# Two-layer transformer block: modulated norms, gated FFNs, attention and retention mixer

A Trainium2 kernel in Tile, and a series of changes to it. Each change is traced through the code, then its result is given.

For each of two layers the kernel runs a gated FFN, a mixer (windowed attention with sinks plus decayed retention) and a second FFN on a residual `h` that stays in SBUF. Most fp32 matmul operands are split into `float32r` high and low parts, TensorE sums their products in eight one-bank `ps` tiles, and ScalarE and VectorE evacuate them. Weights stream through `raw`, all but `ada_w` on into `whi` and `wlo`, while generators held in `Filler` objects interleave the modulation matmuls and projections with other work. Post-norm gate rows go through DRAM tiles in `gdram` and are broadcast to all partitions. The framework derives every semaphore from tile accesses, and a tile waits for a free slot of its tag before its first write.

## The inputs

The reference program's inputs, by name, type and shape:

~~~text
x: float32 [1, 256, 1024]
c: float32 [1, 1024]
ctx: float32 [1, 256, 1024]
c_ctx: float32 [1024]
ada_w: float32 [2, 1024, 9216]
ada_b: float32 [2, 9216]
norm_pre: float32 [2, 3, 1024]
norm_post: float32 [2, 3, 1024]
ffn1_wi: float32 [2, 1024, 5632]
ffn1_wo: float32 [2, 2816, 1024]
ffn2_wi: float32 [2, 1024, 5632]
ffn2_wo: float32 [2, 2816, 1024]
w_in: float32 [2, 1024, 2304]
w_out: float32 [2, 1024, 1024]
attn_sink: float32 [2, 8]
ret_decay_fwd: float32 [2, 4]
ret_decay_bwd: float32 [2, 4]
ret_gn: float32 [2, 512]
~~~

## The kernel

This version passes the check below.

~~~python
from contextlib import ExitStack
import concourse.bass as bass
import concourse.tile as tile
from concourse import mybir
from concourse._compat import with_exitstack
from concourse.masks import make_identity
F32 = mybir.dt.float32
R = mybir.dt.float32r
AF = mybir.ActivationFunctionType
ALU = mybir.AluOpType
AX = mybir.AxisListType
P = 128
L = 2
D = 1024
KT = 8
NFF = 22
TOK = 512
LAT = 256
NMOD = 9
RMS_EPS = 1e-6
GN_EPS = 1e-5
NEG = -1e30
@with_exitstack
def hybrid_kernel(ctx: ExitStack, tc: tile.TileContext, A: dict, out: bass.AP):
    nc = tc.nc
    pool = lambda name, bufs, **kw: ctx.enter_context(tc.tile_pool(name=name, bufs=bufs, **kw))
    const = pool("const", 1)
    wp = pool("w", 1)
    act = pool("act", 1)
    t2 = pool("t2", 1)
    ps_p = pool("ps", 8, space=bass.MemoryType.PSUM)
    dram = pool("dram", 1, space=bass.MemoryType.DRAM)
    def psum(shape, name="ps"):
        return ps_p.tile(shape, F32, tag="ps", name=name)
    def t2k(shape, dt=F32, name="t"):
        return t2.tile(shape, dt, tag="t2k", name=name, bufs=24)
    def t4k(shape, dt=F32, name="u"):
        return t2.tile(shape, dt, tag="t4k", name=name, bufs=6)
    def small(shape, name, bufs=4):
        return t2.tile(shape, F32, tag=name, name=name, bufs=bufs)
    ident = const.tile([P, P], F32, name="ident")
    make_identity(nc, ident)
    identr = const.tile([P, P], R, name="identr")
    nc.vector.tensor_copy(identr, ident)
    mhalf = const.tile([P, 4], F32, name="mhalf")
    nc.vector.memset(mhalf, -0.5)
    perm = const.tile([P, 2, P], F32, name="perm")
    trir = const.tile([P, 2, P], R, name="trir")
    gpre = const.tile([P, L, 3, KT], F32, name="gpre")
    rope = const.tile([P, 4, 256], F32, name="rope")
    edge = const.tile([P, 384], F32, name="edge")
    negsink = const.tile([P, L, 8], F32, name="negsink")
    sink = const.tile([P, L, 8], F32, name="sink")
    lg = const.tile([P, L, 2, 4], F32, name="lg")
    lgk = const.tile([P, 4, L, 2, 4], F32, name="lgk")
    shT = const.tile([P, 3, KT, 2], F32, name="shT")
    scT = const.tile([P, 3, KT, 2], F32, name="scT")
    ctile = const.tile([P, KT, 32], F32, name="ctile")
    vz = [const.tile([P, 2, 320], R, name=f"vz{t}") for t in range(4)]
    for v in vz:
        nc.gpsimd.memset(v.bitcast(F32), 0.0)
    h = act.tile([P, 4, D], F32, name="h")
    c_in = small([P, KT, 2], "c_in", 1)
    nc.sync.dma_start(c_in, A["cT"])
    nc.vector.memset(ctile, 0.0)
    nc.scalar.activation(ctile[:, :, 0:2], c_in, AF.Silu)
    for t in range(4):
        nc.gpsimd.dma_start(h[:, t, :], A["tok"][t])
    nc.gpsimd.dma_start(gpre, A["gpre"])
    nc.gpsimd.dma_start(perm, A["perm"])
    tri = t2k([P, 2, P], name="tri")
    nc.gpsimd.dma_start(tri, A["tri"])
    nc.gpsimd.dma_start(sink, A["sink"])
    nc.gpsimd.dma_start(rope, A["rope"])
    nc.gpsimd.dma_start(edge, A["edge"])
    nc.vector.tensor_copy(trir, tri)
    nc.vector.tensor_scalar_mul(negsink, sink, -1.0)
    dec = small([P, 16], "dec", 1)
    nc.gpsimd.dma_start(dec, A["decay"])
    eb = small([P, 16], "eb", 1)
    nc.vector.memset(eb, 2.718281828459045)
    na = small([P, 16], "na", 1)
    nc.vector.tensor_scalar_mul(na, dec, -1.0)
    nc.vector.tensor_tensor(out=na, in0=na, in1=dec, op=ALU.min)
    z = small([P, 16], "z", 1)
    nc.gpsimd.tensor_tensor(out=z, in0=eb, in1=na, op=ALU.pow)
    w = small([P, 16], "wz", 1)
    nc.vector.tensor_scalar_add(w, z, 2.0)
    nc.vector.reciprocal(w, w)
    nc.vector.tensor_mul(w, w, z)
    w2 = small([P, 16], "w2", 1)
    nc.vector.tensor_mul(w2, w, w)
    acc = small([P, 16], "accz", 1)
    nc.vector.tensor_scalar(out=acc, in0=w2, scalar1=1.0 / 19, scalar2=1.0 / 17, op0=ALU.mult, op1=ALU.add)
    for n in (15, 13, 11, 9, 7, 5, 3, 1):
        nc.vector.tensor_mul(acc, acc, w2)
        nc.vector.tensor_scalar_add(acc, acc, 1.0 / n)
    nc.vector.tensor_mul(acc, acc, w)
    nc.vector.tensor_scalar_mul(acc, acc, 2.0)
    nc.vector.tensor_scalar_min(dec, dec, 0.0)
    lgf = lg.rearrange("p l d h -> p (l d h)")
    nc.vector.tensor_sub(lgf, dec, acc)
    for n, v in enumerate((-1.0, 128.0, 256.0, 384.0)):
        nc.vector.tensor_scalar_mul(lgk[:, n].rearrange("p l d h -> p (l d h)"), lgf, v)
    def load_raw(src, shape):
        raw = wp.tile([P, 1024], F32, tag="raw", name="raw", bufs=5)
        n = shape[0] * shape[1]
        nc.sync.dma_start(raw[:, :n], src)
        return raw[:, :n].rearrange("p (a b) -> p a b", a=shape[0])
    def load_w(src, shape):
        raw = load_raw(src, shape)
        hi = wp.tile([P, shape[0], shape[1]], R, tag="whi", name="whi", bufs=3)
        lo = wp.tile([P, shape[0], shape[1]], R, tag="wlo", name="wlo", bufs=3)
        nc.scalar.activation(hi, raw, AF.Copy)
        nc.vector.tensor_sub(lo, raw, hi.bitcast(F32))
        return hi, lo
    def mm3(ps, shi, slo, mhi, mlo, first, last):
        nc.tensor.matmul(ps, lhsT=shi, rhs=mhi, start=first, stop=False)
        nc.tensor.matmul(ps, lhsT=shi, rhs=mlo, start=False, stop=False)
        nc.tensor.matmul(ps, lhsT=slo, rhs=mhi, start=False, stop=last)
    gdram = {}
    def ada_steps(l, m):
        ps = psum([P, 256], "ps_ada")
        for k in range(KT):
            wr = load_raw(A["ada_w"][l, m, k], (1, D))
            for j in range(4):
                nc.tensor.matmul(ps[32 * j:32 * j + 32, :], lhsT=ctile[:, k, :],
                                 rhs=wr[:, 0, 256 * j:256 * j + 256], start=(k == 0), stop=(k == KT - 1))
            yield
        ab = small([P, 256], "ab", 1)
        nc.gpsimd.dma_start(ab, A["ada_b"][l, m])
        mod = small([P, 256], "mod", 1)
        nc.vector.tensor_add(mod, ps, ab)
        sub, kind = divmod(m, 3)
        if kind == 2:
            gp = small([P, 256], "ab", 1)
            nc.gpsimd.dma_start(gp, A["gpost"][l, sub])
            nc.vector.scalar_tensor_tensor(out=mod, in0=mod, scalar=(1.0 if sub == 1 else 0.5), in1=gp,
                                           op0=ALU.mult, op1=ALU.mult)
            gd = dram.tile([P, 256], F32, name=f"gd{l}{m}", tag=f"gd{l}{m}")
            nc.gpsimd.dma_start(gd, mod)
            gdram[l, sub] = gd
        else:
            pt = psum([P, 2, P], "ps_mt")
            for c2 in range(2):
                nc.tensor.transpose(pt[:, c2, :], mod[:, 128 * c2:128 * c2 + 128], ident)
            dst = shT if kind == 0 else scT
            for s in range(2):
                v = pt.rearrange("p c (j r) -> p j c r", r=32)[:, :, :, s]
                o = dst[:, sub, :, s].rearrange("p (j c) -> p j c", c=2)
                if kind == 0:
                    nc.vector.tensor_copy(o, v)
                else:
                    g = gpre[:, l, sub, :].rearrange("p (j c) -> p j c", c=2)
                    nc.vector.scalar_tensor_tensor(out=o, in0=v, scalar=1.0, in1=g, op0=ALU.add, op1=ALU.mult)
        yield
    class Filler:
        def __init__(self):
            self.todo = []
        def add(self, l, ms):
            self.todo += [ada_steps(l, m) for m in ms]
        def step(self, n=1):
            while self.todo and n > 0:
                try:
                    next(self.todo[0])
                    n -= 1
                except StopIteration:
                    self.todo.pop(0)
        def drain(self):
            self.step(10 ** 6)
    ada = Filler()
    def gate_tiles(l, sub, streams):
        gt = act.tile([P, 2, 4, 256], F32, tag="gm", name="gate")
        rows = gdram[l, sub].rearrange("(j r) c -> r j c", r=32)
        for s in range(streams):
            nc.sync.dma_start(gt[:, s], rows[s:s + 1].to_broadcast([P, 4, 256]))
        return [gt[:, s].rearrange("p j c -> p (j c)") for s in range(streams)]
    def rstd_of(ss, n, eps, name="rstd", scale=1.0 / D):
        r = small([P, n], name, 6)
        nc.vector.tensor_scalar(out=r, in0=ss, scalar1=scale, scalar2=eps, op0=ALU.mult, op1=ALU.add)
        nc.gpsimd.tensor_tensor(out=r, in0=r, in1=mhalf[:, :n], op=ALU.pow)
        return r
    def pre_norm(l, sub, streams):
        uhi = act.tile([P, KT, TOK], R, tag="uhi", name="uhi")
        ulo = act.tile([P, KT, TOK], R, tag="ulo", name="ulo")
        for s in range(streams):
            xn = []
            for t in (2 * s, 2 * s + 1):
                x = t4k([P, D], name="xn")
                ss = small([P, 1], "ss", 6)
                nc.scalar.activation(x, h[:, t, :], AF.Square, accum_out=ss)
                r = rstd_of(ss, 1, RMS_EPS)
                nc.vector.tensor_scalar_mul(x, h[:, t, :], r)
                xn.append(x)
            for k2 in range(0, KT, 2):
                pt = psum([P, 2, 256], "ps_tr")
                for k in (0, 1):
                    for i in (0, 1):
                        nc.tensor.transpose(pt[:, k, 128 * i:128 * i + 128],
                                            xn[i][:, 128 * (k2 + k):128 * (k2 + k) + 128], ident)
                uf = t2k([P, 2, 256], name="uf")
                cols = slice(256 * s, 256 * s + 256)
                for k in (0, 1):
                    sc, sh = scT[:, sub, k2 + k, s:s + 1], shT[:, sub, k2 + k, s:s + 1]
                    nc.scalar.activation(uf[:, k, :], pt[:, k, :], AF.Identity, scale=sc, bias=sh)
                nc.vector.tensor_copy(uhi[:, k2:k2 + 2, cols], uf)
                nc.vector.tensor_sub(ulo[:, k2:k2 + 2, cols], uf, uhi[:, k2:k2 + 2, cols].bitcast(F32))
        return uhi, ulo
    def post_half(y, gates, t, half):
        junk = small([P, 512], "junk", 1)
        ss = small([P, 1], "ssy", 12)
        nc.scalar.activation(junk, y, AF.Square, accum_out=ss)
        x = t2k([P, 512], name="x")
        nc.vector.tensor_mul(x, y, gates[t // 2][:, 512 * half:512 * half + 512])
        return ss, x
    def post_norm(parts, t):
        st = small([P, 1], "ssum", 6)
        nc.vector.tensor_add(st, parts[0][0], parts[1][0])
        r = rstd_of(st, 1, RMS_EPS)
        for i in (0, 1):
            hh = h[:, t, 512 * i:512 * i + 512]
            nc.vector.scalar_tensor_tensor(out=hh, in0=parts[i][1], scalar=r, in1=hh, op0=ALU.mult, op1=ALU.add)
    def ffn(l, name, sub, streams, nfill):
        n = LAT * streams
        nt = n // P
        uhi, ulo = pre_norm(l, sub, streams)
        wi, wo = A[name + "_wi"], A[name + "_wo"]
        g = []
        for f in range(NFF):
            w4 = [load_w(wi[l, 2 * f + ab], (KT, P)) for ab in range(2)]
            gf = t2k([P, n], name="g")
            spans = [(LAT * s, LAT * s + LAT) for s in range(streams)] if f == 0 else [(0, n)]
            for c0, c1 in spans:
                ps = [psum([P, c1 - c0], "ps_up") for _ in range(2)]
                order = [(k, ab) for k in range(KT) for ab in range(2)] if f == 0 else \
                        [(k, ab) for ab in range(2) for k in range(KT)]
                for k, ab in order:
                    hi, lo = w4[ab]
                    mm3(ps[ab], hi[:, k, :], lo[:, k, :], uhi[:, k, c0:c1], ulo[:, k, c0:c1], k == 0, k == KT - 1)
                nc.scalar.activation(gf[:, c0:c1], ps[0], AF.Silu)
                nc.vector.tensor_mul(gf[:, c0:c1], gf[:, c0:c1], ps[1])
            g.append(gf)
            ada.step(nfill * (f + 1) // NFF - nfill * f // NFF)
        gates = gate_tiles(l, sub, streams)
        parts = [[None, None] for _ in range(nt)]
        for half in range(2):
            ys = [psum([P, 512], "ps_dn") for _ in range(nt)]
            def prep(c):
                hi, lo = load_w(wo[l, half, :, 1024 * c:1024 * c + 1024], (2, 512))
                ghi = t4k([P, 2, n], R, name="ghi")
                glo = t4k([P, 2, n], R, name="glo")
                for i in (0, 1):
                    nc.scalar.activation(ghi[:, i, :], g[2 * c + i], AF.Copy)
                    nc.vector.tensor_sub(glo[:, i, :], g[2 * c + i], ghi[:, i, :].bitcast(F32))
                return hi, lo, ghi, glo
            def mm(c, w4, t):
                hi, lo, ghi, glo = w4
                for i in (0, 1):
                    f = 2 * c + i
                    cs = slice(128 * t, 128 * t + 128)
                    nc.tensor.matmul(ys[t], lhsT=ghi[:, i, cs], rhs=hi[:, i, :], start=(f == 0), stop=False)
                    nc.tensor.matmul(ys[t], lhsT=glo[:, i, cs], rhs=hi[:, i, :], start=False, stop=False)
                    nc.tensor.matmul(ys[t], lhsT=ghi[:, i, cs], rhs=lo[:, i, :], start=False, stop=(f == NFF - 1))
            n_c = NFF // 2
            for c in range(n_c - 2):
                w4 = prep(c)
                for t in range(nt):
                    mm(c, w4, t)
            tail = [(c, prep(c)) for c in (n_c - 2, n_c - 1)]
            for t in range(nt):
                for c, w4 in tail:
                    mm(c, w4, t)
                parts[t][half] = post_half(ys[t], gates, t, half)
                if half:
                    post_norm(parts[t], t)
    def mixer(l, last):
        streams = 1 if last else 2
        nq = LAT * streams
        nt = nq // P
        uhi, ulo = pre_norm(l, 1, 2)
        gn = t2.tile([P, 512], F32, tag="gn", name="gn", bufs=1)
        nc.gpsimd.dma_start(gn, A["gn"][:, l, :])
        fill = Filler()
        def proj_T(ct, n, done):
            hi, lo = load_w(A["w_in"][l, ct], (KT, P))
            ps = psum([P, n], "ps_pj")
            for k in range(KT):
                mm3(ps, hi[:, k, :], lo[:, k, :], uhi[:, k, :n], ulo[:, k, :n], k == 0, k == KT - 1)
                if k % 2:
                    yield
            done(ps)
        def proj_tok(c0, n_t, done):
            pss = [psum([P, 512], "ps_pk") for _ in range(n_t)]
            for c in range(4):
                hi, lo = load_w(A["w_in_t"][l, c0, c], (2, 512))
                for t in range(n_t):
                    for i in (0, 1):
                        k = 2 * c + i
                        cs = slice(128 * t, 128 * t + 128)
                        nc.tensor.matmul(pss[t], lhsT=uhi[:, k, cs], rhs=hi[:, i, :], start=(k == 0), stop=False)
                        nc.tensor.matmul(pss[t], lhsT=ulo[:, k, cs], rhs=hi[:, i, :], start=False, stop=False)
                        nc.tensor.matmul(pss[t], lhsT=uhi[:, k, cs], rhs=lo[:, i, :], start=False, stop=(k == KT - 1))
                    yield
            done(pss)
        def roped(ps, n, which, scale=1.0):
            qf = t2k([P, n], name="qf")
            nc.scalar.activation(qf, ps, AF.Copy, scale=scale)
            pp = psum([P, LAT], "ps_pm")
            nc.tensor.matmul(pp, lhsT=perm[:, which, :], rhs=qf[:, :LAT], start=True, stop=True)
            tmp = t2k([P, LAT], name="rt")
            nc.vector.tensor_mul(tmp, pp, rope[:, 2 * which + 1, :])
            nc.vector.tensor_mul(qf[:, :LAT], qf[:, :LAT], rope[:, 2 * which, :])
            nc.vector.tensor_add(qf[:, :LAT], qf[:, :LAT], tmp)
            return qf
        def hi_over_lo(qf, n):
            qe = t2k([P, n], R, name="qe")
            qo = t2k([P, n], R, name="qo")
            nc.scalar.activation(qe[0:64], qf[0:64], AF.Copy)
            nc.vector.tensor_sub(qe[64:128], qf[0:64], qe[0:64].bitcast(F32))
            nc.scalar.activation(qo[64:128], qf[64:128], AF.Copy)
            nc.scalar.activation(qo[0:64], qo[64:128].bitcast(F32), AF.Copy)
            nc.vector.tensor_sub(qo[64:128], qf[64:128], qo[64:128].bitcast(F32))
            return [qe, qo]
        def twice(qf, n):
            r = []
            for par in range(2):
                a, b = 64 * par, 64 * (1 - par)
                zh = t2k([P, n], R, name="zh")
                zl = t2k([P, n], R, name="zl")
                nc.scalar.activation(zh[a:a + 64], qf[a:a + 64], AF.Copy)
                nc.vector.tensor_sub(zl[a:a + 64], qf[a:a + 64], zh[a:a + 64].bitcast(F32))
                nc.scalar.activation(zh[b:b + 64], zh[a:a + 64].bitcast(F32), AF.Copy)
                nc.vector.tensor_copy(zl[b:b + 64], zl[a:a + 64].bitcast(F32))
                r.append((zh, zl))
            return r
        kst, qst = [], []
        def values(ps):
            vf = t2k([P, TOK], name="vf")
            nc.vector.tensor_copy(vf, ps)
            vt = psum([P, 4, P], "ps_vt")
            for t in range(4):
                nc.tensor.transpose(vt[:, t, :], vf[:, 128 * t:128 * t + 128], ident)
                src = vt[:, t, :].rearrange("p (g d) -> p g d", g=2)
                v = vz[t][:, :, 64:320].rearrange("p w (g c) -> p w g c", g=2)
                nc.scalar.activation(v[:, 0, :, 0:64], src, AF.Copy)
                nc.vector.tensor_sub(v[:, 1, :, 0:64], src, v[:, 0, :, 0:64].bitcast(F32))
        mixA = act.tile([P, 4, nq], F32, tag="gm", name="mixA")
        pT = {}
        def scores(g, qt, hh):
            hd = 4 * g + hh
            k0 = 0 if qt < 2 else LAT
            nk = TOK - k0
            qs = slice(128 * qt, 128 * qt + 128)
            ps = psum([P, nk], "ps_sc")
            nc.tensor.matmul(ps, lhsT=qst[hd][:, qs], rhs=kst[g][0][:, k0:], start=True, stop=False)
            nc.tensor.matmul(ps, lhsT=qst[hd][:, qs], rhs=kst[g][1][:, k0:], start=False, stop=(qt >= 2))
            if qt < 2:
                c0 = 128 * (1 - qt)
                nc.tensor.matmul(ps[:, c0:c0 + 128], lhsT=identr, rhs=trir[:, qt, :], start=False, stop=True)
            mx = small([P, 1], "mx", 6)
            nc.vector.tensor_reduce(out=mx, in_=ps, op=ALU.max, axis=AX.X)
            nc.vector.tensor_scalar(out=mx, in0=mx, scalar1=-0.125, scalar2=negsink[:, l, hd:hd + 1],
                                    op0=ALU.mult, op1=ALU.min)
            p = t2k([P, nk], name="p")
            den = small([P, 2], "den", 6)
            nc.scalar.activation(p, ps, AF.Exp, bias=mx, scale=0.125, accum_out=den[:, 0:1])
            nc.scalar.activation(den[:, 1:2], sink[:, l, hd:hd + 1], AF.Exp, bias=mx)
            rd = small([P, 1], "rd", 6)
            nc.vector.tensor_add(rd, den[:, 0:1], den[:, 1:2])
            nc.vector.reciprocal(rd, rd)
            nc.vector.tensor_scalar_mul(p, p, rd)
            return p
        def weights_T(g, qt, hh, p):
            nkt = 4 if qt < 2 else 2
            if hh < 2:
                pT[g, qt, hh] = [t4k([P, nkt, 2, P], R, name="pT") for _ in range(2)]
            pt = psum([P, nkt, P], "ps_pt")
            for k in range(nkt):
                nc.tensor.transpose(pt[:, k, :], p[:, 128 * k:128 * k + 128], ident)
            ph, pl = pT[g, qt, hh % 2]
            nc.scalar.activation(ph[:, :, hh // 2, :], pt, AF.Copy)
            nc.vector.tensor_sub(pl[:, :, hh // 2, :], pt, ph[:, :, hh // 2, :].bitcast(F32))
        def weighted(g, qt):
            k0 = 0 if qt < 2 else 2
            po = psum([P, 2, P], "ps_po")
            steps = [(k, par, w) for par in range(2) for k in range(4 - k0) for w in range(3)]
            for i, (k, par, w) in enumerate(steps):
                c0 = 128 * g + 64 * (1 - par)
                nc.tensor.matmul(po, lhsT=vz[k0 + k][:, int(w == 1), c0:c0 + 128],
                                 rhs=pT[g, qt, par][int(w == 2)][:, k], start=(i == 0), stop=(i == len(steps) - 1))
            nc.vector.tensor_copy(mixA[:, 2 * g:2 * g + 2, 128 * qt:128 * qt + 128], po)
        def keys(ps):
            kst.extend(twice(roped(ps, TOK, 0), TOK))
        def queries(ps):
            qst.extend(hi_over_lo(roped(ps, nq, 0), nq))
        fill.todo = [proj_T(4, TOK, keys), proj_T(0, nq, queries), proj_T(5, TOK, values), proj_T(1, nq, queries)]
        fill.drain()
        qrs, krs, vr, sg = [], [], [], []
        def ret_values(pss):
            for ps in pss:
                v2 = t4k([P, 4, 2, P], R, name="vr")
                src = ps.rearrange("p (h e) -> p h e", h=4)
                nc.scalar.activation(v2[:, :, 0, :], src, AF.Copy)
                nc.vector.tensor_sub(v2[:, :, 1, :], src, v2[:, :, 0, :].bitcast(F32))
                vr.append(v2)
        def ret_gates(pss):
            for ps in pss:
                s_ = t2k([P, 512], name="sg")
                nc.scalar.activation(s_, ps, AF.Silu)
                nc.vector.tensor_mul(s_, s_, gn)
                sg.append(s_)
        fill.todo = [proj_T(2, nq, queries), proj_T(3, nq, queries)]
        fill.todo += [proj_T(6 + pr, nq, lambda ps: qrs.extend(twice(roped(ps, nq, 1), nq))) for pr in range(2)]
        fill.todo += [proj_T(8 + pr, TOK, lambda ps: krs.extend(hi_over_lo(roped(ps, TOK, 1, scale=0.125), TOK)))
                      for pr in range(2)]
        fill.todo += [proj_tok(1, nt, ret_gates)]
        pieces = 24 + 4 * nt
        heads = [(g, qt, hh) for g in range(2) for qt in range(nt) for hh in range(4)]
        ahead = 2
        ps_ = {}
        for i in range(len(heads) + ahead + 1):
            if i < len(heads):
                if heads[i][0] == 1:
                    while len(qst) < 8:
                        fill.step()
                ps_[i] = scores(*heads[i])
            fill.step(pieces * (i + 1) // len(heads) - pieces * i // len(heads))
            j = i - ahead
            if 0 <= j < len(heads):
                weights_T(*heads[j], ps_.pop(j))
            j -= 1
            if j >= 0 and heads[j][2] == 3:
                weighted(*heads[j][:2])
        fill.drain()
        def decay(hd):
            lf, lb = lg[:, l, 0, hd:hd + 1], lg[:, l, 1, hd:hd + 1]
            k = lambda n, d: lgk[:, n, l, d, hd:hd + 1]
            a1 = t2k([P, 384], name="a1")
            a2 = t2k([P, 384], name="a2")
            nc.vector.tensor_scalar(out=a1, in0=edge, scalar1=0.0, scalar2=lf, op0=ALU.max, op1=ALU.mult)
            nc.vector.tensor_scalar(out=a2, in0=edge, scalar1=0.0, scalar2=k(0, 1), op0=ALU.min, op1=ALU.mult)
            nc.vector.tensor_add(a1, a1, a2)
            dt = t2k([P, 384], name="dt")
            nc.scalar.activation(dt, a1, AF.Exp)
            wt = t2k([P, 2, 256], name="wt")
            wb = t2k([P, 2, 256], name="wb")
            for b in range(2):
                nc.scalar.activation(wt[:, b, :], edge[:, 128:384], AF.Exp, scale=lf, bias=k(2 - b, 0))
                nc.scalar.activation(wb[:, b, :], edge[:, 128:384], AF.Exp, scale=k(0, 1), bias=k(2 + b, 1))
            nc.vector.tensor_add(wt, wt, wb)
            return (dt[:, 128:384], dt[:, 0:256]), (wt[:, 0, :], wt[:, 1, :])
        ret_p = {}
        def ret_scores(hd):
            ks, (zh, zl) = krs[hd], qrs[hd]
            dt, wt = decay(hd)
            for s in range(streams):
                q0 = LAT * s
                both = []
                for k0, mask in [(0, dt), (LAT, wt)] if s == 0 else [(LAT, dt)]:
                    ps = psum([P, 2, 256], "ps_rs")
                    for b in range(2):
                        st = ks[:, k0 + 128 * b:k0 + 128 * b + 128]
                        nc.tensor.matmul(ps[:, b, :], lhsT=st, rhs=zh[:, q0:q0 + 256], start=True, stop=False)
                        nc.tensor.matmul(ps[:, b, :], lhsT=st, rhs=zl[:, q0:q0 + 256], start=False, stop=True)
                    pm = t2k([P, 2, 256], name="pm")
                    for b in range(2):
                        nc.vector.tensor_mul(pm[:, b, :], ps[:, b, :], mask[b])
                    hi = t2k([P, 2, 256], R, name="pmh")
                    lo = t2k([P, 2, 256], R, name="pml")
                    nc.scalar.activation(hi, pm, AF.Copy)
                    nc.vector.tensor_sub(lo, pm, hi.bitcast(F32))
                    both += [(x[:, b, :], k0 // P + b) for b in range(2) for x in (hi, lo)]
                ret_p[hd, s] = both
        ret_y = {}
        def ret_out(hd):
            for s in range(streams):
                both = ret_p.pop((hd, s))
                for i in range(2):
                    qt = 2 * s + i
                    py = psum([P, 2, P], "ps_ry")
                    for n_, (pp, kt) in enumerate(both):
                        nc.tensor.matmul(py, lhsT=pp[:, 128 * i:128 * i + 128], rhs=vr[kt][:, hd], start=(n_ == 0),
                                         stop=(n_ == len(both) - 1))
                    y = small([P, P], "yr", 8)
                    y2 = small([P, P], "yr2", 1)
                    nc.scalar.activation(y2, py[:, 1, :], AF.Copy)
                    nc.vector.tensor_add(y, py[:, 0, :], y2)
                    st = small([P, 6], "bst", 4)
                    mv = small([P, 2], "bmv", 4)
                    nc.vector.bn_stats(out=st, in_=y)
                    nc.vector.bn_aggr(out=mv, in_=st)
                    r = rstd_of(mv[:, 1:2], 1, GN_EPS, scale=1.0)
                    nc.vector.tensor_scalar(out=y, in0=y, scalar1=mv[:, 0:1], scalar2=r, op0=ALU.subtract, op1=ALU.mult)
                    nc.vector.tensor_mul(y, y, sg[qt][:, 128 * hd:128 * hd + 128])
                    ret_y[hd, qt] = y
        def ret_T(hd):
            po = psum([P, nq], "ps_ro")
            for qt in range(nt):
                nc.tensor.transpose(po[:, 128 * qt:128 * qt + 128], ret_y.pop((hd, qt)), ident)
            nc.scalar.activation(mhi[:, 4 + hd, :nq], po, AF.Copy)
            nc.vector.tensor_sub(mlo[:, 4 + hd, :nq], po, mhi[:, 4 + hd, :nq].bitcast(F32))
        fill.todo = [proj_tok(0, 4, ret_values)]
        ret_scores(0)
        fill.step(8)
        ret_scores(1)
        fill.drain()
        mhi = act.tile([P, KT, TOK], R, tag="uhi", name="mhi")
        mlo = act.tile([P, KT, TOK], R, tag="ulo", name="mlo")
        ys = {}
        parts = [[None, None] for _ in range(nt)]
        def wout(half, first, tail):
            if first:
                for t in range(nt):
                    ys[t, half] = psum([P, 512], "ps_wo")
            def mm(c, w2, t):
                hi, lo = w2
                ts_ = slice(128 * t, 128 * t + 128)
                for i in (0, 1):
                    k = 2 * c + i
                    y = ys[t, half]
                    nc.tensor.matmul(y, lhsT=mhi[:, k, ts_], rhs=hi[:, i, :], start=(k == 0), stop=False)
                    nc.tensor.matmul(y, lhsT=mlo[:, k, ts_], rhs=hi[:, i, :], start=False, stop=False)
                    nc.tensor.matmul(y, lhsT=mhi[:, k, ts_], rhs=lo[:, i, :], start=False, stop=(k == KT - 1))
            load = lambda c: load_w(A["w_out"][l, half, :, 1024 * c:1024 * c + 1024], (2, 512))
            for c in first:
                w2 = load(c)
                for t in range(nt):
                    mm(c, w2, t)
                    yield
            if tail:
                ws = [(c, load(c)) for c in tail]
                for t in range(nt):
                    for c, w2 in ws:
                        mm(c, w2, t)
                    parts[t][half] = post_half(ys[t, half], gates, t, half)
                    if half:
                        post_norm(parts[t], t)
                    yield
        for k in range(4):
            nc.scalar.activation(mhi[:, k, :nq], mixA[:, k, :], AF.Copy)
            nc.vector.tensor_sub(mlo[:, k, :nq], mixA[:, k, :], mhi[:, k, :nq].bitcast(F32))
        gates = gate_tiles(l, 1, streams)
        fill.todo = [wout(0, (0, 1), ())]
        ret_out(0)
        for hd in range(4):
            if hd + 2 < 4:
                ret_scores(hd + 2)
            fill.step(nt // 2)
            ret_T(hd)
            if hd + 1 < 4:
                ret_out(hd + 1)
        fill.todo += [wout(0, (), (2, 3)), wout(1, (0, 1), (2, 3))]
        fill.drain()
    ada.add(0, (1, 0))
    ada.drain()
    for l in range(L):
        last = l == L - 1
        if l == 0:
            ada.add(0, (2, 4, 3, 5, 7, 6, 8))
            ffn(l, "ffn1", 0, 2, 63)
        else:
            ada.add(1, (2, 4, 3, 5, 7, 6, 8))
            ffn(l, "ffn1", 0, 2, 63)
        ada.drain()
        mixer(l, last)
        if not last:
            ada.add(1, (1, 0))
        ffn(l, "ffn2", 2, 1 if last else 2, 18)
        ada.drain()
    for t in range(2):
        nc.sync.dma_start(out[128 * t:128 * t + 128, :], h[:, t, :])
def _constants(np):
    f = np.float32
    base = f(10000.0)
    inv = base ** (-np.arange(16, dtype=f) / f(16))
    row = np.repeat(np.arange(4, dtype=f), 64)[:, None] * inv
    col = np.tile(np.arange(64, dtype=f), 4)[:, None] * inv
    invr = base ** (-np.linspace(0.0, 1.0, 32, dtype=f))
    ar = np.arange(256, dtype=f)[:, None] * invr
    d = np.arange(128) % 64
    rope = np.zeros((128, 4, 256), f)
    perm = np.zeros((128, 2, 128), f)
    for p in range(128):
        a = (row if d[p] < 32 else col)[:, d[p] % 16]
        rope[p, 0] = np.cos(a)
        rope[p, 1] = np.sin(a) if d[p] % 32 >= 16 else -np.sin(a)
        perm[p - d[p] + d[p] // 32 * 32 + (d[p] + 16) % 32, 0, p] = 1
        a = ar[:, d[p] % 32]
        rope[p, 2] = np.cos(a)
        rope[p, 3] = np.sin(a) if d[p] >= 32 else -np.sin(a)
        perm[p - d[p] + (d[p] + 32) % 64, 1, p] = 1
    edge = (np.arange(384)[None, :] - 128 - np.arange(128)[:, None]).astype(f)
    i, j = np.arange(128)[:, None], np.arange(128)[None, :]
    tri = np.stack([np.where(j <= i, 0, NEG), np.where(j >= i, 0, NEG)], 1).astype(f)
    return {"rope": rope, "perm": perm, "edge": edge, "tri": tri}
def _layout(np, inp):
    c = np.ascontiguousarray
    a = dict(_constants(np))
    a["tok"] = c(np.concatenate([inp["x"].reshape(256, D), inp["ctx"].reshape(256, D)]).reshape(4, 128, D))
    a["cT"] = c(np.stack([inp["c"].reshape(D), inp["c_ctx"].reshape(D)], -1).reshape(KT, 128, 2).transpose(1, 0, 2))
    a["ada_w"] = c(inp["ada_w"].reshape(L, KT, 128, NMOD, D).transpose(0, 3, 1, 2, 4))
    def rows(v):
        out = np.zeros(v.shape[:-1] + (4, 32, 256), v.dtype)
        out[..., 0, :] = out[..., 1, :] = v.reshape(v.shape[:-1] + (4, 256))
        return c(out.reshape(v.shape[:-1] + (128, 256)))
    a["ada_b"] = rows(inp["ada_b"].reshape(L, NMOD, D))
    a["gpost"] = rows(inp["norm_post"])
    a["gpre"] = c(inp["norm_pre"].reshape(L, 3, KT, 128).transpose(3, 0, 1, 2))
    for n in ("ffn1", "ffn2"):
        wi = inp[n + "_wi"].reshape(L, KT, 128, 2, NFF, 128).transpose(0, 4, 3, 2, 1, 5)
        a[n + "_wi"] = c(wi).reshape(L, 2 * NFF, 128, 1024)
        wo = inp[n + "_wo"].reshape(L, NFF, 128, 2, 512).transpose(0, 3, 2, 1, 4)
        a[n + "_wo"] = c(wo).reshape(L, 2, 128, NFF * 512)
    w = inp["w_in"]
    ct = w[:, :, :1280].reshape(L, KT, 128, 10, 128).transpose(0, 3, 2, 1, 4)
    a["w_in"] = c(ct).reshape(L, 10, 128, 1024)
    wt = w[:, :, 1280:].reshape(L, 4, 2, 128, 2, 512).transpose(0, 4, 1, 3, 2, 5)
    a["w_in_t"] = c(wt).reshape(L, 2, 4, 128, 1024)
    a["w_out"] = c(inp["w_out"].reshape(L, KT, 128, 2, 512).transpose(0, 3, 2, 1, 4)).reshape(L, 2, 128, KT * 512)
    a["sink"] = c(np.broadcast_to(inp["attn_sink"][None], (128, L, 8)))
    dec = np.stack([inp["ret_decay_fwd"], inp["ret_decay_bwd"]], 1).reshape(1, L * 8)
    a["decay"] = c(np.broadcast_to(dec, (128, L * 8)))
    a["gn"] = c(np.broadcast_to(inp["ret_gn"][None], (128, L, 512)))
    return a
def kernel(**inputs):
    import numpy as np
    import concourse.bacc as bacc
    from concourse.bass_utils import run_bass_kernel_spmd as run
    arrays = _layout(np, {k: np.asarray(v) for k, v in inputs.items()})
    nc = bacc.Bacc("TRN2", target_bir_lowering=False, num_devices=1)
    aps = {n: nc.dram_tensor("in_" + n, a.shape, mybir.dt.from_np(a.dtype), kind="ExternalInput").ap()
           for n, a in arrays.items()}
    out = nc.dram_tensor("out_h", (LAT, D), F32, kind="ExternalOutput").ap()
    with tile.TileContext(nc, schedule_with_timeline_sim=True) as tc:
        hybrid_kernel(tc, aps, out)
    r = run(nc, [{"in_" + n: a for n, a in arrays.items()}], core_ids=[0])
    return r.results[0]["out_h"].reshape(1, LAT, D)
~~~

## The check

Each version is built for the chip and then run in the instruction-level simulator with its race detector on. The run must end, and the outputs must be finite and agree with the reference within bounds. A version can fail by a data race (a PSUM bank conflict among them), a semaphore race, a deadlock, NaN or inf, wrong values, a read of memory that it has not written, or a refusal by the build. The simulator fills memory that was never written with NaN and refuses most reads of bytes that still belong to an earlier tile. Tile gives a tile its slot at its first write; tiles of one tag take their slots in the order in which the code first writes them, while other ready work may be reordered; a deadlock over slots is found when the kernel is built.

## Change 1, to the kernel above

This one passes the check and is taken as given; later changes start from it.

~~~diff
--- before.py
+++ after.py
@@ -103,7 +103,7 @@
     for n, v in enumerate((-1.0, 128.0, 256.0, 384.0)):
         nc.vector.tensor_scalar_mul(lgk[:, n].rearrange("p l d h -> p (l d h)"), lgf, v)
     def load_raw(src, shape):
-        raw = wp.tile([P, 1024], F32, tag="raw", name="raw", bufs=5)
+        raw = wp.tile([P, 1024], F32, tag="raw", name="raw", bufs=3)
         n = shape[0] * shape[1]
         nc.sync.dma_start(raw[:, :n], src)
         return raw[:, :n].rearrange("p (a b) -> p a b", a=shape[0])
@@ -170,11 +170,13 @@
             self.step(10 ** 6)
     ada = Filler()
     def gate_tiles(l, sub, streams):
-        gt = act.tile([P, 2, 4, 256], F32, tag="gm", name="gate")
-        rows = gdram[l, sub].rearrange("(j r) c -> r j c", r=32)
+        g = []
         for s in range(streams):
-            nc.sync.dma_start(gt[:, s], rows[s:s + 1].to_broadcast([P, 4, 256]))
-        return [gt[:, s].rearrange("p j c -> p (j c)") for s in range(streams)]
+            gt = t2.tile([P, 4, 256], F32, tag=f"gate{s}", name=f"gate{s}", bufs=1)
+            rows = gdram[l, sub].rearrange("(j r) c -> r j c", r=32)
+            nc.sync.dma_start(gt, rows[s:s + 1].to_broadcast([P, 4, 256]))
+            g.append(gt.rearrange("p j c -> p (j c)"))
+        return g
     def rstd_of(ss, n, eps, name="rstd", scale=1.0 / D):
         r = small([P, n], name, 6)
         nc.vector.tensor_scalar(out=r, in0=ss, scalar1=scale, scalar2=eps, op0=ALU.mult, op1=ALU.add)
@@ -278,6 +280,7 @@
         nq = LAT * streams
         nt = nq // P
         uhi, ulo = pre_norm(l, 1, 2)
+        gates = gate_tiles(l, 1, streams)
         gn = t2.tile([P, 512], F32, tag="gn", name="gn", bufs=1)
         nc.gpsimd.dma_start(gn, A["gn"][:, l, :])
         fill = Filler()
@@ -344,7 +347,7 @@
                 v = vz[t][:, :, 64:320].rearrange("p w (g c) -> p w g c", g=2)
                 nc.scalar.activation(v[:, 0, :, 0:64], src, AF.Copy)
                 nc.vector.tensor_sub(v[:, 1, :, 0:64], src, v[:, 0, :, 0:64].bitcast(F32))
-        mixA = act.tile([P, 4, nq], F32, tag="gm", name="mixA")
+        mixA = act.tile([P, 4, nq], F32, tag="mixA", name="mixA")
         pT = {}
         def scores(g, qt, hh):
             hd = 4 * g + hh
@@ -539,7 +542,6 @@
         for k in range(4):
             nc.scalar.activation(mhi[:, k, :nq], mixA[:, k, :], AF.Copy)
             nc.vector.tensor_sub(mlo[:, k, :nq], mixA[:, k, :], mhi[:, k, :nq].bitcast(F32))
-        gates = gate_tiles(l, 1, streams)
         fill.todo = [wout(0, (0, 1), ())]
         ret_out(0)
         for hd in range(4):
~~~

## Change 2, on top of change 1

~~~diff
--- before.py
+++ after.py
@@ -133,7 +133,7 @@
         nc.vector.tensor_add(mod, ps, ab)
         sub, kind = divmod(m, 3)
         if kind == 2:
-            gp = small([P, 256], "ab", 1)
+            gp = small([P, 256], "gp", 1)
             nc.gpsimd.dma_start(gp, A["gpost"][l, sub])
             nc.vector.scalar_tensor_tensor(out=mod, in0=mod, scalar=(1.0 if sub == 1 else 0.5), in1=gp,
                                            op0=ALU.mult, op1=ALU.mult)
@@ -484,8 +484,8 @@
                     for n_, (pp, kt) in enumerate(both):
                         nc.tensor.matmul(py, lhsT=pp[:, 128 * i:128 * i + 128], rhs=vr[kt][:, hd], start=(n_ == 0),
                                          stop=(n_ == len(both) - 1))
-                    y = small([P, P], "yr", 8)
-                    y2 = small([P, P], "yr2", 1)
+                    y = small([P, P], "yr", 5)
+                    y2 = small([P, P], "yr2", 2)
                     nc.scalar.activation(y2, py[:, 1, :], AF.Copy)
                     nc.vector.tensor_add(y, py[:, 0, :], y2)
                     st = small([P, 6], "bst", 4)
@@ -547,10 +547,10 @@
         for hd in range(4):
             if hd + 2 < 4:
                 ret_scores(hd + 2)
+            if hd + 1 < 4:
+                ret_out(hd + 1)
             fill.step(nt // 2)
             ret_T(hd)
-            if hd + 1 < 4:
-                ret_out(hd + 1)
         fill.todo += [wout(0, (), (2, 3)), wout(1, (0, 1), (2, 3))]
         fill.drain()
     ada.add(0, (1, 0))
~~~

This change gives `gp` its own tag, sets `yr` to five slots and `yr2` to two, and issues `ret_out(hd + 1)` before `ret_T(hd)`. Two things are to be checked: whether the SBUF pools with the new `gp` tag and the resized `yr` and `yr2` fit in a partition, and whether `yr` has a slot for every `y` tile written before `ret_T(hd)` releases its own.

The `gp` tag adds 1024 bytes to `t2`, `yr` drops from 8 to 5 slots of 512, taking away 1536, and the second `yr2` slot adds 512. The changes cancel, so `t2` stays at 94976 bytes. With `const` at 21024, `w` at 36864 and `act` at 57344 the sum is 210208, below the about 208 KiB usable on a partition.

In layer 0 the four `y` of head `hd` and the first `y` of head `hd + 1` fill the five `yr` slots. The other three adds wait, and their three `py` tiles keep `ps` slots. The transposes of `ret_T(hd)` read only head `hd`, so they may go ahead of those adds, once `po` has a `ps` slot. The `ps_rs` tiles of `ret_scores(hd + 2)` empty into `pm` without a `yr` slot and are not counted. At `hd` = 0, `fill.step(nt // 2)` has written two `ys` tiles: 3 + 2 + 1 = 6 slots. At `hd` = 1 and 2 all four are written: 3 + 4 + 1 = 8 of 8. `po` comes before any later `ps` tile in code order, so it takes the eighth, four `yr` slots come free, and the adds proceed. At `hd` = 3 no `ret_out` follows. In layer 1, 2 + 2 tiles fit in five slots.

Verdict: it passes the check.

Result: the version passed the check.

## Change 3, on top of change 1

~~~diff
--- before.py
+++ after.py
@@ -103,7 +103,7 @@
     for n, v in enumerate((-1.0, 128.0, 256.0, 384.0)):
         nc.vector.tensor_scalar_mul(lgk[:, n].rearrange("p l d h -> p (l d h)"), lgf, v)
     def load_raw(src, shape):
-        raw = wp.tile([P, 1024], F32, tag="raw", name="raw", bufs=3)
+        raw = wp.tile([P, 1024], F32, tag="raw", name="raw", bufs=4)
         n = shape[0] * shape[1]
         nc.sync.dma_start(raw[:, :n], src)
         return raw[:, :n].rearrange("p (a b) -> p a b", a=shape[0])
@@ -133,7 +133,7 @@
         nc.vector.tensor_add(mod, ps, ab)
         sub, kind = divmod(m, 3)
         if kind == 2:
-            gp = small([P, 256], "ab", 1)
+            gp = small([P, 256], "gp", 1)
             nc.gpsimd.dma_start(gp, A["gpost"][l, sub])
             nc.vector.scalar_tensor_tensor(out=mod, in0=mod, scalar=(1.0 if sub == 1 else 0.5), in1=gp,
                                            op0=ALU.mult, op1=ALU.mult)
@@ -547,10 +547,10 @@
         for hd in range(4):
             if hd + 2 < 4:
                 ret_scores(hd + 2)
+            if hd + 1 < 4:
+                ret_out(hd + 1)
             fill.step(nt // 2)
             ret_T(hd)
-            if hd + 1 < 4:
-                ret_out(hd + 1)
         fill.todo += [wout(0, (), (2, 3)), wout(1, (0, 1), (2, 3))]
         fill.drain()
     ada.add(0, (1, 0))
~~~

This change gives `raw` a fourth slot, moves `gp` from tag `ab` to its own tag, and issues `ret_out(hd + 1)` before `ret_T(hd)`. Two things are to be checked: whether the SBUF pools with the added `raw` slot and the `gp` tile fit in a partition, and whether `yr` has enough slots for the `y` tiles of two heads at once.

Every SBUF tile is padded to a multiple of 32 bytes on each partition. `const` takes 21024 bytes, of which the four `vz` tiles take 10240. `w` holds four `raw`, three `whi` and three `wlo` slots of 4096, so 40960. `act` holds three 16384-byte tiles and `mixA` at 8192, so 57344. Of the about 208 KiB usable, these three leave at most 93664 for `t2`.

`t2` held 94976 bytes in the version it starts from: 49152 for `t2k`, 24576 for `t4k`, 8192 for the gates, 4096 for `yr` and 8960 for the other tags. `gp` is [P, 256] in fp32, 1024 bytes under a tag of its own, so the pool now asks for 96000. That exceeds what is left by at least 2336 bytes.

Each `ret_out` writes `nt` = 4 tiles `y` in layer 0, and two heads are live before `ret_T(hd)` reads the first, so 4 + 4 = 8 fill the eight `yr` slots exactly; in layer 1 the count is 2 + 2. That place holds, but the build stops at the placement of `t2`.

Verdict: the build refuses it.

Result: the version was refused by the build.

~~~text
ValueError: Not enough space for pool "t2" with 93.75 kb per partition, max_allocated=0 in MemoryType.SB. There was 91.3125 kb per partition left
  Pool allocated at kernel.py:26
  line 637, in kernel: hybrid_kernel(tc, aps, out)
~~~

## Change 4, on top of change 1

~~~diff
--- before.py
+++ after.py
@@ -103,7 +103,7 @@
     for n, v in enumerate((-1.0, 128.0, 256.0, 384.0)):
         nc.vector.tensor_scalar_mul(lgk[:, n].rearrange("p l d h -> p (l d h)"), lgf, v)
     def load_raw(src, shape):
-        raw = wp.tile([P, 1024], F32, tag="raw", name="raw", bufs=3)
+        raw = wp.tile([P, 1024], F32, tag="raw", name="raw", bufs=4)
         n = shape[0] * shape[1]
         nc.sync.dma_start(raw[:, :n], src)
         return raw[:, :n].rearrange("p (a b) -> p a b", a=shape[0])
@@ -484,7 +484,7 @@
                     for n_, (pp, kt) in enumerate(both):
                         nc.tensor.matmul(py, lhsT=pp[:, 128 * i:128 * i + 128], rhs=vr[kt][:, hd], start=(n_ == 0),
                                          stop=(n_ == len(both) - 1))
-                    y = small([P, P], "yr", 8)
+                    y = small([P, P], "yr", 4)
                     y2 = small([P, P], "yr2", 1)
                     nc.scalar.activation(y2, py[:, 1, :], AF.Copy)
                     nc.vector.tensor_add(y, py[:, 0, :], y2)
~~~

This change gives `raw` four slots instead of three and `yr` four slots instead of eight. Two things are to be checked: whether each `ret_T(hd)` comes, in code order, before the `ret_out(hd + 1)` writes that need its `yr` slots, and whether the SBUF pools with the larger `raw` and smaller `yr` fit in a partition.

`ret_out(0)` writes four `y` tiles in layer 0, filling the four `yr` slots. Each trip then issues `ret_T(hd)`, whose four transposes read and pop them, and only after it `ret_out(hd + 1)`, whose adds write four new ones. The transposes need the `y` tiles of head `hd` and a `ps` slot for `po`. The `ps` tiles still held when `po` is due are at most four `ys`, since the `ps_rs` tiles of `ret_scores(hd + 2)` empty into `pm`, and the `py` tiles of head `hd + 1` come after `po` in the code. So `po` gets one of the remaining slots, the transposes wait on nothing of head `hd + 1`, and the four slots return. In layer 1 each head needs two.

Per partition `const` takes 21024 bytes, `act` 57344, and `w` with four `raw`, three `whi` and three `wlo` slots 40960. `yr` at 4 × 512 gives back 2048 bytes of the 94976 that `t2` held in the version it starts from, leaving 92928. The sum is 212256, below the about 212800 bytes usable on a partition, so the pools fit.

Verdict: it passes the check.

Result: the version passed the check.

## Change 5, on top of change 1

~~~diff
--- before.py
+++ after.py
@@ -347,7 +347,7 @@
                 v = vz[t][:, :, 64:320].rearrange("p w (g c) -> p w g c", g=2)
                 nc.scalar.activation(v[:, 0, :, 0:64], src, AF.Copy)
                 nc.vector.tensor_sub(v[:, 1, :, 0:64], src, v[:, 0, :, 0:64].bitcast(F32))
-        mixA = act.tile([P, 4, nq], F32, tag="mixA", name="mixA")
+        mixA = act.tile([P, 4, nq], F32, tag="gm", name="mixA")
         pT = {}
         def scores(g, qt, hh):
             hd = 4 * g + hh
@@ -360,7 +360,7 @@
             if qt < 2:
                 c0 = 128 * (1 - qt)
                 nc.tensor.matmul(ps[:, c0:c0 + 128], lhsT=identr, rhs=trir[:, qt, :], start=False, stop=True)
-            mx = small([P, 1], "mx", 6)
+            mx = small([P, 1], "mx", 8)
             nc.vector.tensor_reduce(out=mx, in_=ps, op=ALU.max, axis=AX.X)
             nc.vector.tensor_scalar(out=mx, in0=mx, scalar1=-0.125, scalar2=negsink[:, l, hd:hd + 1],
                                     op0=ALU.mult, op1=ALU.min)
~~~

This change renames the tag of `mixA` from `mixA` to `gm` and raises the slots of `mx` from six to eight. Two things are to be checked: whether no other tile live alongside `mixA` claims the single `gm` slot in `act`, and whether the SBUF pools with two more `mx` slots fit in a partition.

In the version it starts from, `act` holds the tags `uhi`, `ulo` and the default tag of `h`, besides that of `mixA`; the gates live in `t2` under `gate0` and `gate1`. With `tag="gm"`, `mixA` is the only tile of its tag, one slot of 8192 bytes. Layer 0 writes it in `weighted` and reads it last in the `for k in range(4)` copies into `mhi` and `mlo`. Layer 1 has a `mixA` of 4096 bytes, first written by its own `weighted`, and takes the slot once those reads are done. They need nothing from layer 1, so no wait turns back on itself.

An `mx` tile is [P, 1] in fp32, padded to 32 bytes, so two more slots add 64 bytes and `t2` grows from 94976 to 95040. With `const` at 21024, `w` at 36864 and `act` at 57344 the total is 210272, below the about 208 KiB usable on a partition. Each `mx` is written by the reduce, updated in place and read as `bias` by two `AF.Exp` activations, after which its slot is free; eight slots only allow more of them in flight.

Verdict: it passes the check.

Result: the version passed the check.
